# A change to a kernel

A Trainium2 kernel in raw Bass. Each change is traced through the code before it is run; then its result is given, and at the end why.

## The inputs

From the reference program:

~~~python
D_MODEL = 1024
BATCH = 1
SEQ = 128
DEPTH = 2
DEC_BATCH = 1
DEC_SEQ = 512
PAST_LEN = 128
GRID_W = 64
HEAD_DIM = 64
AXIS_DIM = HEAD_DIM // 2
GQA_HEADS = 8
GQA_KV_HEADS = 2
DIFF_HEADS = 4
FOURIER_GROUPS = 4
FOURIER_GROUP_DIM = 128
FOURIER_WIDTH = FOURIER_GROUPS * FOURIER_GROUP_DIM
GQA_WIDTH = GQA_HEADS * HEAD_DIM
GQA_KV_WIDTH = GQA_KV_HEADS * HEAD_DIM
DIFF_QK_WIDTH = DIFF_HEADS * 2 * HEAD_DIM
DIFF_V_WIDTH = DIFF_HEADS * 2 * HEAD_DIM
N_BRANCHES = 3
IN_WIDTH = (FOURIER_WIDTH + GQA_WIDTH + 2 * GQA_KV_WIDTH + 2 * DIFF_QK_WIDTH
            + DIFF_V_WIDTH + N_BRANCHES * D_MODEL)
N_EXPERTS = 16
N_EXPERT_GROUPS = 4
EXPERTS_PER_GROUP = N_EXPERTS // N_EXPERT_GROUPS
TOP_K = 2
D_EXPERT = 256
ROPE_THETA = 10000.0
Q_BLOCK = 128
EPS = 1e-6
kernel_name = 'hybrid_fourier_gqa_diffattn_moe_prefix_dit_step'
F32 = jnp.float32
~~~

The reference program's inputs, by name, type and shape:

~~~text
x_prompt: float32 [1, 128, 1024]
x_sample: float32 [1, 512, 1024]
cache_gqa_k: float32 [1, 2, 128, 2, 64]
cache_gqa_v: float32 [1, 2, 128, 2, 64]
cache_diff_k: float32 [1, 2, 128, 4, 2, 64]
cache_diff_v: float32 [1, 2, 128, 4, 128]
c: float32 [1, 1024]
c_ctx: float32 [1024]
norm1_g: float32 [2, 1024]
w_mod: float32 [2, 1024, 6144]
b_mod: float32 [2, 6144]
w_in: float32 [2, 1024, 5888]
gqa_q_norm: float32 [2, 64]
gqa_k_norm: float32 [2, 64]
diff_lambda: float32 [2, 4, 64]
diff_subln_g: float32 [2, 128]
w_fourier: float32 [2, 512, 1024]
w_gqa_o: float32 [2, 512, 1024]
w_diff_o: float32 [2, 512, 1024]
w_out: float32 [2, 1024, 1024]
norm2_g: float32 [2, 1024]
w_router: float32 [1024, 16]
router_bias: float32 [16]
w_e_gate: float32 [2, 16, 1024, 256]
w_e_up: float32 [2, 16, 1024, 256]
w_e_down: float32 [2, 16, 256, 1024]
final_norm_g: float32 [1024]
~~~

## The kernel

This version passes the check below. Parts that the changes do not touch are left out, as marked.

~~~python
from contextlib import ExitStack
import numpy as np
import concourse.bass as bass
from concourse import mybir
F32 = mybir.dt.float32
F32R = mybir.dt.float32r
ALU = mybir.AluOpType
ACT = mybir.ActivationFunctionType
AX = mybir.AxisListType
P = 128
D = 1024
KD = D // P
DEPTH = 2
N_PROMPT, N_SAMPLE, N_PAST = 128, 512, 128
TOK = N_PROMPT + N_SAMPLE
TT = TOK // P
HALF = TOK // 2
KEYS = N_PAST + N_SAMPLE
HD = 64
QH, KVH, DH = 8, 2, 4
FG, FGD = 4, 128
BW = 512
IN_COLS = 2816
WC = 256
# ... lines 25 to 28 left out
CH_QG, CH_KVG, CH_QD, CH_KD, CH_VD, CH_GATE = 2, 4, 5, 7, 9, 11
# ... lines 30 to 32 left out
I32 = mybir.dt.int32
N_OVER = (2 * TOK - NE) // P
# ... lines 35 to 40 stand in the diff
        ctx.enter_context(nc.allow_non_contiguous_dma(reason="small strided loads"))
        base = (nc.sbuf_base + 63) // 64 * 64
        def at(name, shape, off, dt=F32):
            assert name not in names and off % 32 == 0
            names.add(name)
            return nc.alloc_sbuf_tensor_at(name, shape, dt, offset=base + off)
        K = 1024
# ... lines 48 to 53 left out
        cond_T = at("cond_T", [P, KD, 2], o + 1024)
        mod_T = [at(f"mod_T{i}", [P, 48, 2], off) for i, off in enumerate((o + 1088, o + 3072))]
# ... lines 56 to 62 left out
        wr = at("wr", [P, (KD + 1) * NE], o + 2304)
        bias_bc = at("bias_bc", [P, NE], o + 3456)
# ... lines 65 to 74 stand in the diff
        def pair(n):
            return psum[:, 2 * (n % 4):2 * (n % 4) + 2, :]
        def flat(n):
            return pair(n).rearrange("p a b -> p (a b)")
# ... lines 79 to 83 left out
        h_rows = nc.dram_tensor("h_rows", (SLOTS, D), F32, kind="Internal").ap()
        y_rows = nc.dram_tensor("y_rows", (SLOTS, D), F32, kind="Internal").ap()
        s_small = sem("small_loaded")
        s_store = sem("stores_done")
        s_rows0 = sem("h_rows_cleared")
# ... lines 89 to 106 left out
        def rstd_of(dve, st, var, rstd):
            dve.wait_ge(st[1], KD)
            dve.tensor_scalar(var[:, :].rearrange("p (a b) -> p a b", a=2), pair(3)[:, :, 0:HALF],
                              1.0 / D, EPS, ALU.mult, ALU.add).then_inc(st[2], 1)
# ... lines 111 to 135 left out
        def add_gated(dve, f, src, gate, done):
            parts = ((0, 0, 0, P), (1, 0, P, HALF), (1, 1, 0, HALF))
            for s, hf, c0, c1 in parts:
                xs = x_T[:, f, hf * HALF + c0:hf * HALF + c1]
                ins = dve.scalar_tensor_tensor(out=xs, in0=src[:, hf, c0:c1], scalar=gate[:, f, s:s + 1], in1=xs,
                                               op0=ALU.mult, op1=ALU.add)
            ins.then_inc(done, 1)
# ... lines 143 to 153 left out
        def setup_act_loads(act):
# ... lines 155 to 157 left out
            act.dma_start(row_sum[:, :], a["c_row_sum"]).then_inc(s_k, 16)
# ... lines 159 to 179 left out
        def setup_dve(dve):
            dve.wait_ge(s_c1, 1)
            dve.tensor_tensor(cond_u[:, :], cond_r[:, :], cond_s[:, :], ALU.mult).then_inc(s_c2, 1)
            for kc in range(KD):
                dve.wait_ge(s_xt, kc + 1)
                dve.tensor_copy(x_T[:, kc, :], flat(kc % 3)[:, 0:TOK]).then_inc(s_xe, 1)
            dve.wait_ge(s_c3, 1)
            dve.tensor_copy(cond_T[:, :, :], flat(3)[:, 0:2 * KD].rearrange("p (k s) -> p k s", s=2)).then_inc(s_c4, 1)
            dve.wait_ge(s_xe, KD)
            dve.wait_ge(s_c4, 1)
        MC = 2 * D // 512
        MB2 = 2 * D // P
        wm = [at(f"wm{i}", [P, KD, 512], Z + 56 * K + 16 * K * i if i < 3 else 40 * K) for i in range(4)]
# ... lines 193 to 196 left out
        lam_pr = at("lam_pr", [P, 2, HD], T + 3 * K // 2)
        lam_s = at("lam_s", [P, 2], T + 2 * K)
# ... lines 199 to 207 stand in the diff
        m_0, m_c, m_mm, m_ev, m_tr, m_cp, m_done, m_l, m_sg, s_row, s_lay = (sem(x) for x in (
            "cond_pad_cleared", "cond_pad_ready", "mod_product", "mod_evacuated", "mod_turned", "mod_kept", "mod_done", "lambda_step",
            "subln_gain", "gain_rows_loaded", "layer_small_loaded"))
        M = Z
        raw = [at(f"raw{i}", [P, KD, WC], M + 8 * K * i) for i in range(2)]
        whi = [at(f"whi{i}", [P, KD, WC], M + 16 * K + 8 * K * i, F32R) for i in range(2)]
        wlo = [at(f"wlo{i}", [P, KD, WC], M + 32 * K + 8 * K * i, F32R) for i in range(2)]
        M += 48 * K
        pw = [at(f"pw{i}", [P, 4, WC], M + 4 * K * i) for i in range(2)]
# ... lines 217 to 270 left out
        t_s, t_max, t_exp, t_p, t_tr, t_pt, t_pv, t_o, t_l = (sem(x) for x in (
# ... lines 272 to 295 left out
        n_x = {r: n for n, r in enumerate(turned)}
# ... lines 297 to 300 left out
        att = [("g", hp, t) for hp in range(QH // 2) for t in range(TT)]
        att += [("d", h, t) for h in range(DH) for t in range(TT)]
# ... lines 303 to 312 stand in the diff
        def k_slice(i, m, c0, c1):
            kind, h, t = att[i]
            return k_T[HD * m:HD * m + HD, h // 2 if kind == "g" else 2 + h, c0:c1]
        def key_tiles(t):
# ... lines 317 to 324 stand in the diff
        gu_raw = [at(f"xw_gu_raw{i}", [P, 2, KD, DE], Z + 16 * K * i) for i in range(2)]
        gu_lo = [at(f"xw_gu_lo{i}", [P, 2, KD, DE], Z + 32 * K + 16 * K * i, F32R) for i in range(2)]
        gu_hi = [at(f"xw_gu_hi{i}", [P, 2, KD, DE], Z + 80 * K - 16 * K * i, F32R) for i in range(2)]
        d_raw = [at(f"xw_d_raw{i}", [P, 2, D], Z + 96 * K + 8 * K * i) for i in range(3)]
# ... lines 329 to 336 left out
        before = at("before", [P, P], Z + 143 * K + 256)
# ... lines 338 to 343 left out
        sums = at("route_sums", [P, 3 * P], RT)
# ... lines 345 to 386 left out
        def keep_turned(act, f):
            act.wait_ge(k_t, f + 1)
            act.activation(h_tok[:, :, :].rearrange("p t (l c h) -> p t l c h", l=KD, c=KD)[:, :, :, f, :],
                           flat(2 - 2 * (f % 2))[:, 0:TOK].rearrange("p (t h l) -> p t l h", t=TT, l=KD), ACT.Copy).then_inc(k_a, 1)
# ... lines 391 to 412 left out
        tiles = []
# ... lines 414 to 426 left out
        for layer in range(DEPTH):
            first, last = layer == 0, layer == DEPTH - 1
# ... lines 429 to 434 left out
            with nc.Block() as block:
                @block.sync
                def _(sp):
# ... lines 438 to 441 left out
                    def stream(i):
                        if i >= 2 + ahead:
                            sp.wait_ge(w_lo, i - 1 - ahead)
                        if i < N_WIN:
                            src = w_in[:, :, i * WC:(i + 1) * WC]
                        elif i < N_WIN + 12:
                            m, b = divmod(i - N_WIN, 3)
                            c0 = IN_COLS + b * D + m * WC
                            src = w_in[:, :, c0:c0 + WC]
                        else:
                            m = i - N_WIN - 12
                            src = w_out[:, :, m * WC:(m + 1) * WC]
                        sp.dma_start(raw[i % 2][:, :, :], src).then_inc(w_ld[i % 2], 16)
                    def load_mod0(j):
                        sp.dma_start(wm[j][:, :, :], w_mod[:, :, j * 512:(j + 1) * 512]).then_inc(m_ld[j], 16)
# ... lines 457 to 484 left out
                    def load_rest(k):
# ... lines 486 to 492 left out
                        l, c0 = rest_columns(k)
                        w = a["w_mod"][l].rearrange("(k p) n -> p k n", p=P)[:, :, c0:c0 + WC]
                        sp.dma_start(wm_rest[b][:, :, :], w).then_inc(m2_ld[b], 16)
# ... lines 496 to 500 left out
                    for n in range(12):
                        m, b = divmod(n, 3)
                        if n == 0:
                            sp.wait_ge(t_pv, NA)
                            sp.wait_ge(t_o, NA)
                            if first:
                                sp.wait_ge(m2_cp, 3)
                        if n >= 2:
                            sp.wait_ge(g_pfull, 2 * (n - 1))
                        sp.dma_start(pw[n % 2][:, :, :], w_br[b][:, :, m * WC:(m + 1) * WC]).then_inc(p_ld[n % 2], 16)
# ... lines 511 to 516 left out
                    if first:
                        sp.wait_ge(s_rows0, 16)
                @block.gpsimd
                def _(pool):
                    if first:
                        pool.memset(wr[:, KD * NE:(KD + 1) * NE], 0.0)
                        pool.memset(eps[:, :], EPS)
                        pool.memset(cond_pad[:, :, :], 0.0).then_inc(m_0, 1)
# ... lines 525 to 546 left out
                def _(act):
# ... lines 548 to 586 left out
                    for n, u in enumerate(units):
# ... lines 588 to 591 left out
                        elif u[0] == "ab":
                            act.activation(ab[:, u[1] % 2, :], flat(n)[:, 0:6 * P], ACT.Copy).then_inc(s_free, 1)
                            if u[1] in (1, 2):
                                hi(u[1] + 1)
                        elif u[0] == "y":
                            act.activation(y_T[:, u[1], 0:P], pair(n)[:, 0, 0:P], ACT.Copy)
                            act.activation(y_T[:, u[1], P:TOK], pair(n)[:, 1, :], ACT.Copy).then_inc(s_free, 1)
# ... lines 599 to 601 left out
                        elif u[0] == "z":
# ... lines 603 to 607 left out
                            if c == CH_KVG:
                                act.activation(v_tok[:, key_tile(t), 0:P], flat(n)[:, P:2 * P], ACT.Copy)
                                act.activation(z_s[:, i % 4, 0:P], flat(n)[:, 0:P], ACT.Copy).then_inc(s_free, 1)
                            elif c >= CH_VD:
                                c0 = P + (c - CH_VD) * WC
                                act.activation(v_tok[:, key_tile(t), c0:c0 + WC], flat(n)[:, 0:WC], ACT.Copy).then_inc(s_free, 1)
                            else:
                                if c in (CH_KD, CH_KD + 1) and t == 0:
                                    c0 = (c - CH_KD) * WC
                                    act.activation(k_out_d[:, c0:c0 + WC], flat(n)[:, 0:WC], ACT.Copy)
                                act.activation(z_s[:, i % 4, :], flat(n)[:, 0:WC], ACT.Copy).then_inc(s_free, 1)
# ... lines 619 to 627 left out
                            if t == TT - 1 and c + 2 <= CH_GATE + (0 if first else 1):
                                hi(c + 2)
                        else:
                            c, t = u[1:]
                            kt = key_tile(t)
                            src = flat(n)[:, 0:WC].rearrange("p (c k) -> p c k", c=2)
                            if c in (CH_QG, CH_QG + 1, CH_QD, CH_QD + 1):
                                q0 = 2 * (c - CH_QG) if c < CH_QD else 4 + 2 * (c - CH_QD)
                                act.activation(q_T[:, q0:q0 + 2, t * P:(t + 1) * P], src, ACT.Copy,
                                               scale=SCALE).then_inc(s_free, 1)
# ... lines 638 to 654 stand in the diff
                    def keep_T(i):
                        n, w = (2 if att[i][0] == "g" else 1), keys_of(i)
                        act.wait_ge(t_tr, i + 1)
                        if i == 0:
                            act.wait_ge(w_lo, N_WIN + (1 if first else 2) - ahead)
# ... lines 660 to 663 left out
                    for i in range(NA + 2):
                        if i < NA:
# ... lines 666 to 668 left out
                    act.wait_ge(t_o, NA)
                    for j in range(TT * DH):
# ... lines 671 to 673 left out
                        act.activation(prob[:, j % 4, 0:P], od[:, t, h, :], ACT.Square,
                                       accum_out=od_ss[:, j:j + 1]).then_inc(d_sq, 1)
                    act.wait_ge(d_1, 1)
                    act.activation(od_r[:, :], od_ss[:, :], ACT.Sqrt).then_inc(d_2, 1)
                    if first:
                        hi(N_WIN + 1)
                    for m in range(4):
                        for b in range(3):
                            for fc in range(2):
# ... lines 683 to 686 left out
                                act.activation(sig_m[:, g % 2, :].rearrange("p (a b) -> p a b", a=2),
                                               pair(g % 2)[:, :, 0:HALF], ACT.Sigmoid).then_inc(g_sig, 1)
                            if (m, b) == (0, 0):
                                for h in range(DH):
                                    act.wait_ge(d_t, h + 1)
# ... lines 692 to 697 stand in the diff
                            act.wait_ge(g_acc, 4 * (m + 1))
                            act.activation(mg_hi[:, 2 * m + fc, :], mg[:, fc, :], ACT.Copy).then_inc(g_hi, 1)
                    act.wait_ge(g_pfull, 24)
                    for s in range(2):
                        for kc in range(KD):
                            ins = act.activation(diag[:, s, kc, :], ident[:, :], ACT.Copy, scale=shift2[:, kc, s:s + 1])
                    ins.then_inc(c_dg, 1)
                    for f in range(KD):
# ... lines 706 to 710 left out
                        if 1 <= f <= 4:
                            s, hf = divmod(f - 1, 2)
                            act.wait_ge(c_sh, f)
                            act.activation(shift_row[:, s, :].rearrange("p (l m) -> p l m", l=KD)[:, :, hf * 64:(hf + 1) * 64],
# ... lines 715 to 717 left out
                def _(dve):
                    def scaled_gain(mul, col, g0):
                        return dve.scalar_tensor_tensor(
                            out=mul[:, :, :], in0=mods[:, col:col + 8, :], scalar=1.0,
                            in1=gain_T[:, g0:g0 + 8].unsqueeze(2).to_broadcast([P, KD, 2]), op0=ALU.add, op1=ALU.mult)
# ... lines 723 to 729 stand in the diff
                        dve.tensor_copy(gain_1[:, :], psum[:, 4, 64:80])
                        dve.tensor_copy(bias_T[:, :, :], psum[:, 4, 0:P].rearrange("p (l c) -> p l c", l=DEPTH)[:, :, 16:64]).then_inc(m_cp, 1)
                        dve.wait_ge(m_cp, 2)
                        dve.wait_ge(m_tr, MC)
                        dve.tensor_tensor(mods[:, 0:MB2, :], psum[:, 5, 0:2 * MB2].rearrange("p (c s) -> p c s", s=2),
                                          bias_T[:, 0, 0:MB2].unsqueeze(2).to_broadcast([P, MB2, 2]), ALU.add).then_inc(m_cp, 1)
                        dve.wait_ge(m_cp, 3)
                    scaled_gain(mul1, 8, 0).then_inc(m_done, 1)
                    if first:
# ... lines 739 to 743 left out
                    dve.tensor_reduce(lam_s[:, :], lam_pr[:, :, :], AX.X, ALU.add).then_inc(m_l, 1)
# ... lines 745 to 762 left out
                    def step(ins):
                        n_rope[0] += 1
                        ins.then_inc(s_r, 1)
                        dve.wait_ge(s_r, n_rope[0])
                    n_sqrt = 0
                    for i, (c, t) in enumerate(turned):
# ... lines 769 to 778 left out
                        if is_gqa(c):
                            dve.wait_ge(s_vs, 3 * n_sqrt + 1)
                            dve.tensor_reduce(z_ss[:, 0:nh], z_q[:, 0:w].rearrange("p (h d) -> p h d", d=HD),
                                              AX.X, ALU.add).then_inc(s_vs, 1)
                            dve.wait_ge(s_vs, 3 * n_sqrt + 2)
                            dve.tensor_scalar(z_v[:, 0:nh], z_ss[:, 0:nh], 1.0 / HD, EPS, ALU.mult, ALU.add).then_inc(s_vs, 1)
# ... lines 785 to 790 left out
                        if c == CH_KVG:
                            dst = z_r[:, i % 4, :].rearrange("p (h u d) -> p h u d", h=2, u=2)
# ... lines 793 to 805 left out
                        for hb in range(2):
                            s_bc = sin[:, :, hb, :].unsqueeze(1).to_broadcast([P, nh, 2, 16])
# ... lines 808 to 812 left out
                        if c == CH_KVG:
                            step(dve.tensor_tensor(outs[0], outs[0], tv, ALU.add))
                            dve.tensor_copy(outs[1], outs[0]).then_inc(s_rope, 1)
                        else:
                            dve.tensor_tensor(outs[0], outs[0], tv, ALU.add).then_inc(s_rope, 1)
                    def maxima(i):
# ... lines 819 to 825 stand in the diff
                        dve.wait_ge(t_exp, 2 * i + 2)
                        dve.reciprocal(small[:, r, 4:6], small[:, s:s + 2, 1]).then_inc(t_l, 1)
                        dve.wait_ge(t_l, n_inv + 1)
                        if att[i][0] == "g":
                            for m in range(2):
                                ins = dve.tensor_scalar(prob_of(i, m), prob_of(i, m), small[:, r, 4 + m:5 + m], None, ALU.mult)
                            ins.then_inc(t_p, 1)
                            return n_inv + 1
                        dve.scalar_tensor_tensor(out=small[:, r, 6:7], in0=small[:, s, 1:2], scalar=neg_lam[:, 0:1],
                                                 in1=small[:, r, 5:6], op0=ALU.mult, op1=ALU.mult).then_inc(t_l, 1)
                        dve.wait_ge(t_l, n_inv + 2)
# ... lines 837 to 842 stand in the diff
                            dve.wait_ge(s_store, 16 * 4)
                        dve.wait_ge(t_pv, i + 1)
                        if kind == "g":
# ... lines 846 to 859 stand in the diff
                            keep_o(i - 4)
                        if i < NA:
                            maxima(i)
                        if 1 <= i < NA + 1:
                            n_inv = normalise(i - 1, n_inv)
                    if first:
                        dve.wait_ge(t_o, NA)
                    scaled_gain(mul2, 32, 8).then_inc(m2_cp, 1)
                    if first:
# ... lines 869 to 877 stand in the diff
                    dve.reciprocal(od_ss[:, :], od_r[:, :]).then_inc(d_1, 1)
                    dve.wait_ge(d_1, 2)
                    for h in range(DH):
                        rs = od_ss[:, :].rearrange("p (t h) -> p t h", h=DH)[:, :, h]
                        dve.tensor_tensor(od[:, :, h, :], od[:, :, h, :], rs.unsqueeze(2).to_broadcast([P, TT, P]),
                                          ALU.mult).then_inc(d_3, 1)
                    n_acc = 0
                    for m in range(4):
                        for b in range(3):
                            for fc in range(2):
                                g = 6 * m + 2 * b + fc
                                if g == 0:
                                    dve.wait_ge(d_t, DH)
                                dve.wait_ge(g_sig, g + 1)
                                dve.wait_ge(g_pfull, g + 1)
                                src = pair(2 + g % 2)[:, :, 0:HALF]
                                sg = sig_m[:, g % 2, :].rearrange("p (a b) -> p a b", a=2)
                                if b == 0:
                                    if m >= 1:
                                        dve.wait_ge(g_lo, 2 * m)
                                    dst = mg[:, fc, :]
                                else:
                                    dst = mg_t[:, :]
                                dve.tensor_tensor(dst.rearrange("p (a b) -> p a b", a=2), src, sg, ALU.mult).then_inc(g_pfree, 1)
                                if b > 0:
                                    dve.wait_ge(g_pfree, g + 1)
                                    dve.tensor_tensor(mg[:, fc, :], mg[:, fc, :], mg_t[:, :], ALU.add).then_inc(g_acc, 1)
# ... lines 905 to 911 left out
                    dve.tensor_reduce(swr[:, :, :], sw[:, :, :, :], AX.X, ALU.add).then_inc(c_sw, 1)
                    for f in range(KD):
# ... lines 914 to 921 left out
                        if f == KD - 2:
                            dve.wait_ge(c_pe, 1)
                            dve.tensor_copy(crow[:, 0, :], psum[:, 7, 0:NE])
                            dve.tensor_copy(crow[:, 1:TT, :], psum[:, 7, NE:2 * NE].unsqueeze(1).to_broadcast([P, TT - 1, NE])).then_inc(c_sw, 1)
                @block.tensor
                def _(pe):
                    def turn_mod(j):
                        pe.wait_ge(m_ev, j + 1)
# ... lines 930 to 936 stand in the diff
                        for kc in range(KD):
                            sum_squares(pe, n1, sq_mix, kc)
                        pe.wait_ge(s_row, 16 * 3 * DEPTH)
                        pe.transpose(psum[:, 4, 0:P], row_in[:, :], ident[:, :])
                        pe.wait_ge(m_c, 1)
                        for j in range(MC):
                            pe.wait_ge(m_ld[j], 16)
                            if j >= 2:
# ... lines 945 to 951 stand in the diff
                                turn_mod(j - 1)
                        turn_mod(MC - 1)
                    pe.wait_ge(m_done, 1)
                    def feature_major(dst, i, fc, mv_hi, mv_lo, waits=None):
                        for kc in range(KD):
# ... lines 957 to 959 left out
                            mm = mm_split(pe, [dst[:, 0, 0:HALF], dst[:, 1, 0:HALF]],
                                          whi[i % 2][:, kc, cs], wlo[i % 2][:, kc, cs],
                                          [mv_hi[:, kc, 0:HALF], mv_hi[:, kc, HALF:TOK]],
# ... lines 963 to 976 left out
                    for n, u in enumerate(units):
# ... lines 978 to 1020 left out
                        else:
# ... lines 1022 to 1024 left out
                            for q in range(2):
                                mm = pe.transpose(flat(n)[:, q * P:(q + 1) * P], z_r[:, i % 4, q * P:(q + 1) * P], ident[:, :])
                            mm.then_inc(s_full, 1)
                    def scores(i):
                        if i >= 1:
# ... lines 1030 to 1040 stand in the diff
                        pe.wait_ge(t_p, i + 1)
                        if i >= 1:
                            pe.wait_ge(t_pt, i)
                        for m in range(2 if att[i][0] == "g" else 1):
                            for j in range(len(key_tiles(att[i][2]))):
                                mm = pe.transpose(turned_probs[:, m, j * P:(j + 1) * P], prob_of(i, m)[:, j * P:(j + 1) * P],
                                                  ident[:, :])
# ... lines 1048 to 1054 stand in the diff
                        kind, h, t = att[i]
                        tiles = key_tiles(t)
# ... lines 1057 to 1061 left out
                        for j, kt in enumerate(tiles):
# ... lines 1063 to 1066 left out
                                    mm = pe.matmul(psum[HD * m:HD * m + HD, 7, 384:512], v_tok[:, kt, v0:v0 + HD],
                                                   prob_T[i % 2][:, m, j, :], start=st, stop=sp_)
# ... lines 1069 to 1082 stand in the diff
                        if i < NA:
                            scores(i)
                        if 2 <= i < NA + 2:
# ... lines 1086 to 1088 left out
                    def turn_diff():
                        for h in range(DH):
# ... lines 1091 to 1098 left out
                        pe.wait_ge(d_k, DH)
                    pe.wait_ge(t_exp, 2 * NA)
                    pe.wait_ge(t_pt, NA)
                    pe.wait_ge(t_o, NA)
                    if first:
                        turn_rest().then_inc(t_pv, 1)
                    pe.wait_ge(m2_cp, 3 if first else 1)
# ... lines 1106 to 1128 left out
                    def route_sums(f):
                        pe.wait_ge(r_x, f + 1)
                        pe.wait_ge(r_q, f + 1)
                        for q in range(4):
                            c0, w = ((0, 3 * P), (3 * P, 2 * P))[q // 2]
# ... lines 1134 to 1138 left out
                    for f in range(KD):
# ... lines 1140 to 1146 left out
                        feature_major(pair(f % 3), i, f % 2, mg_hi, mg_lo, g_lo if f == 0 else None).then_inc(o_full, 1)
                        if f >= 1:
                            route_sums(f - 1)
                        if 1 <= f <= 4:
                            s, hf = divmod(f - 1, 2)
# ... lines 1152 to 1163 left out
                def _(sp):
                    src = {"g": a["w_e_gate"][layer], "u": a["w_e_up"][layer], "d": a["w_e_down"][layer]}
# ... lines 1166 to 1170 left out
                    def load(i, r, dst, done):
                        kind, e = tiles[i]
                        if kind == "s":
                            sp.dma_start(dst, src[r][e].rearrange("(p k) n -> p k n", p=P)).then_inc(done, 16)
# ... lines 1175 to 1190 left out
                    def load_h(i):
                        sp.wait_ge(x_th, max(i - 1, 1))
                        sp.dma_start(h_sel[i % 2][:, :], h_rows[row0(i):row0(i) + P, :]).then_inc(h_ld[i % 2], 16)
# ... lines 1194 to 1213 left out
                    if not last:
                        sp.wait_ge(x_lo["g"], N_TILES)
                        sp.wait_ge(x_lo["u"], N_TILES)
                        w_in = a["w_in"][layer + 1].rearrange("(k p) n -> p k n", p=P)
                        for c in range(2):
                            sp.dma_start(raw[c][:, :, :], w_in[:, :, c * WC:(c + 1) * WC]).then_inc(nx_ld[c], 16)
# ... lines 1220 to 1223 left out
                    if last:
                        for t in range(TT):
# ... lines 1226 to 1229 left out
                            dst = a["y_prompt"][0] if t == 0 else a["y_sample"][0, (t - 1) * P:t * P, :]
                            sp.dma_start(dst, y_tok[:, t, :]).then_inc(f_s, 16)
                        sp.wait_ge(f_s, 16 * TT)
                @block.gpsimd
                def _(pool):
                    pool.wait_ge(r_st, ROW_STEPS)
                    if first:
                        pool.wait_ge(s_rows0, 16)
# ... lines 1238 to 1243 left out
                    pool.wait_ge(y_st[0], 16 * ((N_TILES + 1) // 2))
                    pool.wait_ge(y_st[1], 16 * (N_TILES // 2))
# ... lines 1246 to 1259 left out
                def _(act):
# ... lines 1261 to 1291 left out
                    act.activation(std_t[:, 3:TT], turned_sums[:, 0:2, 96], ACT.Sqrt, bias=eps[:, :], scale=1.0 / D).then_inc(r_sd, 1)
# ... lines 1293 to 1317 left out
                    if not last:
                        act.wait_ge(x_lo["u"], N_TILES - 1)
# ... lines 1320 to 1337 left out
                    else:
                        for s in range(TT + 3):
                            if s + 1 < TT:
                                scale_a(s + 1)
                            if 2 <= s < TT + 2:
# ... lines 1343 to 1346 left out
                                act.activation(sq_f[:, :], flat(2 + t % 2)[:, :], ACT.Square, accum_out=f_ss[:, t:t + 1]).then_inc(e_sq, 1)
                            if 3 <= s < TT + 2:
                                t = s - 3
                                act.wait_ge(e_rstd, t + 1)
                                act.activation(y_tok[:, t, :], flat(2 + t % 2)[:, :], ACT.Copy, scale=f_rs[:, t:t + 1]).then_inc(f_sc, 1)
# ... lines 1352 to 1356 left out
                def _(dve):
# ... lines 1358 to 1374 left out
                    def finish_rows(t):
                        s = int(t > 0)
                        dve.scalar_tensor_tensor(out=h_tok[:, t, :], in0=h_tok[:, t, :], scalar=rs2[:, t:t + 1], in1=shift_row[:, s, :],
                                                 op0=ALU.mult, op1=ALU.add).then_inc(k_d, 1)
# ... lines 1379 to 1430 left out
                    for t in range(TT):
                        ins = dve.tensor_scalar(pick[:, t, :], iota_1[:, :], key_0[:, t:t + 1], None, ALU.is_equal)
                    ins.then_inc(k_pk, 1)
# ... lines 1434 to 1499 left out
                    if not last:
                        dve.wait_ge(x_gu, N_TILES)
# ... lines 1502 to 1505 left out
                    for t in range(TT + 4):
                        if t < TT:
                            dve.wait_ge(m_za, t + 1)
                            dve.scalar_tensor_tensor(out=y_ab[t][:, 0, :], in0=y_ab[t][:, 1, :], scalar=w_ab[:, 1, t:t + 1],
                                                     in1=y_ab[t][:, 0, :], op0=ALU.mult, op1=ALU.add).then_inc(m_zb, 1)
# ... lines 1511 to 1513 left out
                        if 1 <= t < TT + 1:
                            dve.wait_ge(m_zt, t)
                            s, cols = int(t > 1), slice((t - 1) * P, t * P)
                            for f in range(KD):
                                ins = dve.scalar_tensor_tensor(
                                    out=x_T[:, f, cols], in0=flat((t - 1) % 2)[:, f * P:(f + 1) * P], scalar=gate2[:, f, s:s + 1],
                                    in1=x_T[:, f, cols], op0=ALU.mult, op1=ALU.add)
                            ins.then_inc(x_step, 1)
                        if last and 2 <= t < TT + 2:
                            dve.wait_ge(e_sq, t - 1)
                            dve.tensor_scalar(f_v[:, t - 2:t - 1], f_ss[:, t - 2:t - 1], 1.0 / D, EPS, ALU.mult, ALU.add).then_inc(e_var, 1)
# ... lines 1525 to 1529 left out
                    else:
                        dve.wait_ge(e_sum, TT)
                        dve.tensor_scalar(var_mix[:, 0:P], psum[:, 5, 0:P], 1.0 / D, EPS, ALU.mult, ALU.add).then_inc(e_var, 1)
                        dve.tensor_scalar(var_mix[:, P:TOK], psum[:, 6, :], 1.0 / D, EPS, ALU.mult, ALU.add).then_inc(e_var, 1)
# ... lines 1534 to 1536 left out
                def _(pe):
# ... lines 1538 to 1565 left out
                    def gate_up(i):
                        dst = psum[:, i % 2, :]
# ... lines 1568 to 1580 left out
                    def down(i):
                        pe.wait_ge(x_ak, i + 1)
                        pe.wait_ge(d_ld[i % 3], 16 * (i // 3 + 1))
                        for hf in range(2):
                            if i >= 1:
                                pe.wait_ge(x_y1 if hf else x_y0, i)
# ... lines 1587 to 1619 left out
                    pe.wait_ge(x_y0, N_TILES)
                    pe.wait_ge(x_y1, N_TILES)
# ... lines 1622 to 1649 left out
            clear()
def constants():
# ... lines 1652 to 1658 stand in the diff
    c["c_route"] = np.concatenate([(e[None, :] < e[:, None]).astype(f).ravel(), NE - 1.0 - e, e * 1.0,
                                   np.arange(N_OVER) * 1.0, np.arange(1, TT) * P + 0.5]).astype(f)
    c["c_zero"] = np.zeros((P, D), f)
    c["c_iota"] = np.arange(1, P + 1).astype(f)
    c["c_before"] = np.triu(np.ones((P, P), f), 1)
    c["c_lambda"] = np.array([[x, 1.0 - x] for x in init], f)
    def dft(n):
        k = np.arange(n)
        ang = 2 * np.pi * ((k[:, None] * k[None, :]) % n) / n
        return np.cos(ang), -np.sin(ang)
# ... lines 1669 to 1707 left out
~~~

## The check

Each version is built for the chip and then run in the instruction-level simulator with its race detector on. The run must end, and the outputs must be finite and agree with the reference within bounds. A version can fail by a data race, a semaphore race, a deadlock, NaN or inf, wrong values, a read of memory that it has not written, or a refusal by the build. The simulator fills memory that was never written with NaN and refuses most reads of bytes that still belong to an earlier tile.

## Change 1, to the kernel above

~~~diff
--- before.py
+++ after.py
@@ -35,6 +35,8 @@
 N_TILES = NE + N_OVER
 SLOTS = N_TILES * P
 OVER_SKIP = 64
+GROUP = 10
+PAD = 2 * GROUP - 2
 def build(nc, a, debug=None):
     names = set()
     with ExitStack() as ctx:
@@ -65,10 +67,10 @@
         tie = at("tie", [P, 4, 4], o + 3520)
         small = at("small_stats", [P, 6, 8], o + 2880)
         eps = at("eps", [P, 1], o + 1664)
-        od_ss_row = at("od_ss_and_row_sum", [P, TT * DH + 2], o + 3584)
-        od_ss, row_sum = od_ss_row[:, 0:TT * DH], od_ss_row[:, TT * DH:TT * DH + 2]
-        od_r = at("od_r", [P, TT * DH], o + 3680)
-        Z = o + 3776
+        od_ss_row = at("od_ss_and_row_sum", [P, TT * DH + 2 * GROUP], o + 3584)
+        od_ss, row_sum = od_ss_row[:, 0:TT * DH], od_ss_row[:, TT * DH:TT * DH + 2 * GROUP]
+        od_r = at("od_r", [P, TT * DH], o + 3744)
+        Z = o + 3840
         Z = (Z + 63) // 64 * 64
         LIMIT = nc.sbuf_usable_end - base
         psum = ctx.enter_context(nc.psum_tensor("psum", [P, 8, 512], F32))
@@ -199,9 +201,9 @@
         lam_e = at("lam_e", [P, 2], T + 2 * K + 32)
         lam_d = at("lam_d", [P, 1], T + 2 * K + 64)
         sub_raw = at("sub_raw", [P, 1], T + 2 * K + 96)
-        cond_pad = at("cond_pad", [P, KD, 32], Z + 54 * K)
-        bias_T = at("bias_T", [P, DEPTH, 48], Z + 55 * K)
-        gain_1 = at("gain_next", [P, 16], Z + 55 * K + 512)
+        cond_pad = at("cond_pad", [P, KD, PAD + 32], Z + 54 * K)
+        bias_T = at("bias_T", [P, DEPTH, 48], Z + 55 * K + 576)
+        gain_1 = at("gain_next", [P, 16], Z + 55 * K + 960)
         mod_rows2 = at("mod_rows2", [P, WC], Z + 53 * K)
         m2_ld, m2_cp = [sem(f"wmod_rest_loaded{i}") for i in range(3)], sem("mod_rest_kept")
         m_ld = [sem(f"wmod_loaded{i}") for i in range(4)]
@@ -303,10 +305,13 @@
         NA = len(att)
         N_REST = 4 * D // WC
         N_UNITS = N_REST + 6 * D // WC
-        assert N_UNITS == NA
+        assert N_UNITS == NA and NA % GROUP == 0
         wm_rest = [at(f"wm_rest{i}", [P, KD, WC], Z + off * K) for i, off in enumerate((8, 16, 32))]
         def rest_columns(k):
             return (0, 2 * D + k * WC) if k < N_REST else (1, (k - N_REST) * WC)
+        def group_parts(k0):
+            split = min(max(N_REST - k0, 0), GROUP)
+            return [(u0, u1) for u0, u1 in ((0, split), (split, GROUP)) if u1 > u0]
         def q_slice(i, m):
             kind, h, t = att[i]
             return q_T[HD * m:HD * m + HD, h if kind == "g" else 4 + h, t * P:(t + 1) * P]
@@ -317,8 +322,9 @@
             return [5] if t == 0 else [0, 1, 2, 3, 4]
         def keys_of(i):
             return P * len(key_tiles(att[i][2]))
+        score_words = psum[:, 0:3, :].rearrange("p a b -> p (a b)")[:, 0:2 * KEYS].rearrange("p (m w) -> p m w", m=2)
         def scores_view(i, m):
-            return flat(m)[:, 0:P] if att[i][2] == 0 else pair(m)[:, :, 0:HALF]
+            return score_words[:, m, 0:keys_of(i)]
         def prob_of(i, m):
             return prob[:, 2 * (i % 3) + m, 0:keys_of(i)]
         turned_probs = psum[:, 4:8, :].rearrange("p a b -> p (a b)")[:, 0:1792].rearrange("p (m w) -> p m w", m=2)
@@ -638,17 +644,12 @@
                             else:
                                 k0 = 0 if c == CH_KVG else 2 + 2 * (c - CH_KD)
                                 act.activation(k_T[:, k0:k0 + 2, kt * P:(kt + 1) * P], src, ACT.Copy).then_inc(s_free, 1)
-                    if first:
-                        act.dma_start(h_rows.rearrange("(t p) d -> p t d", p=P),
-                                      a["c_zero"].unsqueeze(1).to_broadcast([P, N_TILES, D])).then_inc(s_rows0, 16)
                     def exps(i):
                         if i >= 3:
                             act.wait_ge(t_tr, i - 2)
                         for m in range(2):
                             act.wait_ge(t_max, 2 * i + m + 1)
                             dst = prob_of(i, m)
-                            if att[i][2] > 0:
-                                dst = dst.rearrange("p (a b) -> p a b", a=2)
                             s = 2 * (i % 3) + m
                             act.activation(dst, scores_view(i, m), ACT.Exp, bias=small[:, s, 0:1],
                                            accum_out=small[:, s, 1:2]).then_inc(t_exp, 1)
@@ -692,6 +693,9 @@
                                     act.wait_ge(m_sg, 1)
                                     act.activation(q_T[:, 4 + h, :], flat(h % 2)[:, 0:TOK], ACT.Copy,
                                                    scale=sub_gain[:, 0:1]).then_inc(d_k, 1)
+                            if first and (m, b) == (0, 2):
+                                act.dma_start(h_rows.rearrange("(t p) d -> p t d", p=P),
+                                              a["c_zero"].unsqueeze(1).to_broadcast([P, N_TILES, D])).then_inc(s_rows0, 16)
                             if N_WIN + 3 * m + b + 2 < N_STREAM:
                                 hi(N_WIN + 3 * m + b + 2)
                         for fc in range(2):
@@ -723,7 +727,7 @@
                     if first:
                         setup_dve(dve)
                         dve.wait_ge(m_0, 1)
-                        dve.tensor_copy(cond_pad[:, :, 0:2], cond_T[:, :, :]).then_inc(m_c, 1)
+                        dve.tensor_copy(cond_pad[:, :, PAD:PAD + 2], cond_T[:, :, :]).then_inc(m_c, 1)
                         rstd_of(dve, n1, var_mix, rstd_mix)
                         dve.wait_ge(m_tr, 1)
                         dve.tensor_copy(gain_T[:, :], psum[:, 4, 0:16]).then_inc(m_cp, 1)
@@ -819,7 +823,7 @@
                         dve.wait_ge(t_s, i + 1)
                         for m in range(2):
                             dve.tensor_reduce(small[:, 2 * (i % 3) + m, 0:1], scores_view(i, m),
-                                              AX.X if att[i][2] == 0 else AX.XY, ALU.max, negate=True).then_inc(t_max, 1)
+                                              AX.X, ALU.max, negate=True).then_inc(t_max, 1)
                     n_inv = 0
                     def normalise(i, n_inv):
                         s, r = 2 * (i % 3), i % 6
@@ -837,6 +841,15 @@
                         dve.scalar_tensor_tensor(out=prob_of(i, 0), in0=prob_of(i, 1), scalar=small[:, r, 6:7],
                                                  in1=prob_of(i, 0), op0=ALU.mult, op1=ALU.add).then_inc(t_p, 1)
                         return n_inv + 2
+                    def keep_mods(k0):
+                        src = psum[:, 7, 256:256 + 4 * GROUP].rearrange("p (q u s) -> p u q s", q=2, s=2)
+                        for u0, u1 in group_parts(k0):
+                            l, c0 = rest_columns(k0 + u0)
+                            c1 = c0 // P + 2 * (u1 - u0)
+                            ins = dve.tensor_tensor(mod_T[l][:, c0 // P:c1, :].rearrange("p (u q) s -> p u q s", q=2), src[:, u0:u1, :, :],
+                                                    bias_T[:, l, c0 // P:c1].rearrange("p (u q) -> p u q", q=2).unsqueeze(3)
+                                                    .to_broadcast([P, u1 - u0, 2, 2]), ALU.add)
+                        return ins
                     def keep_o(i):
                         kind, h, t = att[i]
                         if att[i] == ("d", 0, 0):
@@ -846,14 +859,10 @@
                             ins = dve.tensor_copy(q_T[:, h, t * P:(t + 1) * P], psum[:, 7, 384:512])
                         else:
                             ins = dve.tensor_scalar(od[:, t, h, :], psum[:, 7, 384:512], small[:, i % 6, 4:5], None, ALU.mult)
-                        if first and i >= 1:
-                            l, c0 = rest_columns(i - 1)
-                            c = c0 // P
-                            src = psum[:, 7, 256:260].rearrange("p (c s) -> p c s", s=2)
-                            ins = dve.tensor_tensor(mod_T[l][:, c:c + 2, :], src,
-                                                    bias_T[:, l, c:c + 2].unsqueeze(2).to_broadcast([P, 2, 2]), ALU.add)
-                        if first:
-                            ins = dve.tensor_copy(mod_rows2[:, :], psum[:, 7, 0:WC])
+                        if first and i >= 1 and i % GROUP == 0:
+                            ins = keep_mods(i - GROUP)
+                        if first and i % GROUP == GROUP - 1:
+                            ins = dve.tensor_copy(mod_rows2[:, :], psum[:, 3, 0:WC])
                         ins.then_inc(t_o, 1)
                     for i in range(NA + 4):
                         if i >= 4:
@@ -869,9 +878,7 @@
                         dve.wait_ge(m2_cp, 1)
                         dve.tensor_copy(gain_T[:, :], gain_1[:, :]).then_inc(m2_cp, 1)
                         dve.wait_ge(t_pv, NA + 1)
-                        l, c0 = rest_columns(NA - 1)
-                        dve.tensor_tensor(mod_T[l][:, c0 // P:c0 // P + 2, :], psum[:, 7, 256:260].rearrange("p (c s) -> p c s", s=2),
-                                          bias_T[:, l, c0 // P:c0 // P + 2].unsqueeze(2).to_broadcast([P, 2, 2]), ALU.add).then_inc(m2_cp, 1)
+                        keep_mods(NA - GROUP).then_inc(m2_cp, 1)
                     dve.wait_ge(d_sq, TT * DH)
                     dve.tensor_scalar(od_ss[:, :], od_ss[:, :], 1.0 / (2 * HD), EPS, ALU.mult, ALU.add).then_inc(d_1, 1)
                     dve.wait_ge(d_2, 1)
@@ -930,7 +937,7 @@
                         for q in range(4):
                             c = 4 * j + q
                             mm = pe.matmul(psum[:, 5, 2 * c:2 * c + 2], mod_rows[:, j % 2, q * P:(q + 1) * P],
-                                           row_sum[:, :], start=True, stop=True)
+                                           row_sum[:, 0:2], start=True, stop=True)
                         mm.then_inc(m_tr, 1)
                     if first:
                         setup_pe(pe)
@@ -945,7 +952,7 @@
                                 pe.wait_ge(m_ev, j - 1)
                             for kc in range(KD):
                                 q = kc % 4
-                                mm = pe.matmul(psum[32 * q:32 * q + 32, j % 2, :], cond_pad[:, kc, :], wm[j][:, kc, :],
+                                mm = pe.matmul(psum[32 * q:32 * q + 32, j % 2, :], cond_pad[:, kc, PAD:PAD + 32], wm[j][:, kc, :],
                                                start=(kc < 4), stop=(kc >= 4))
                             mm.then_inc(m_mm, 1)
                             if j >= 1:
@@ -1030,11 +1037,12 @@
                             pe.wait_ge(t_exp, 2 * i)
                         if att[i][2] == 0:
                             for m in range(2):
-                                mm = pe.matmul(flat(m)[:, 0:P], q_slice(i, m), k_slice(i, m, 5 * P, 6 * P), start=True, stop=True)
+                                mm = pe.matmul(scores_view(i, m), q_slice(i, m), k_slice(i, m, 5 * P, 6 * P), start=True, stop=True)
                         else:
                             for hf in range(2):
-                                for m in range(2):
-                                    mm = pe.matmul(pair(m)[:, hf, 0:HALF], q_slice(i, m), k_slice(i, m, hf * HALF, (hf + 1) * HALF),
+                                for m, cut in enumerate((512, 512 - P)):
+                                    c0, c1 = ((0, cut), (cut, KEYS))[hf]
+                                    mm = pe.matmul(scores_view(i, m)[:, c0:c1], q_slice(i, m), k_slice(i, m, c0, c1),
                                                    start=True, stop=True)
                         mm.then_inc(t_s, 1)
                     def turn(i):
@@ -1048,7 +1056,8 @@
                         mm.then_inc(t_tr, 1)
                     def turn_rest():
                         for q in range(2):
-                            mm = pe.matmul(psum[:, 7, 256 + 2 * q:258 + 2 * q], mod_rows2[:, q * P:(q + 1) * P],
+                            c0 = 256 + 2 * GROUP * q
+                            mm = pe.matmul(psum[:, 7, c0:c0 + 2 * GROUP], mod_rows2[:, q * P:(q + 1) * P],
                                            row_sum[:, :], start=True, stop=True)
                         return mm
                     def values(i):
@@ -1069,14 +1078,15 @@
                             else:
                                 mm = pe.matmul(psum[:, 7, 384:512], prob_T[i % 2][:, 0, j, :],
                                                v_tok[:, kt, P + h * P:P + (h + 1) * P], start=st, stop=sp_)
-                        if first and i >= 1:
-                            mm = turn_rest()
                         if first:
+                            j = i % GROUP
+                            if i >= 1 and j == 0:
+                                turn_rest()
                             pe.wait_ge(m2_ld[i % 3], 16 * (i // 3 + 1))
                             for kc in range(KD):
                                 q = kc % 4
-                                mm = pe.matmul(psum[32 * q:32 * q + 32, 7, 0:WC], cond_pad[:, kc, :],
-                                               wm_rest[i % 3][:, kc, :], start=(kc < 4), stop=(kc >= 4))
+                                mm = pe.matmul(psum[32 * q:32 * q + 32, 3, 0:WC], cond_pad[:, kc, PAD - 2 * j:PAD - 2 * j + 32],
+                                               wm_rest[i % 3][:, kc, :], start=(j == 0 and kc < 4), stop=(j == GROUP - 1 and kc >= 4))
                         mm.then_inc(t_pv, 1)
                     pe.wait_ge(s_free, len(units))
                     for i in range(NA + 3):
@@ -1652,7 +1662,7 @@
     f = np.float32
     c = {"c_ident": np.eye(P, dtype=f), "c_ones": np.ones((P, P), f)}
     j = np.arange(4)
-    c["c_row_sum"] = np.array([[float(p % 32 == s) for s in range(2)] for p in range(P)], f)
+    c["c_row_sum"] = np.array([[float(p % 32 == s) for s in range(2 * GROUP)] for p in range(P)], f)
     c["c_tie"] = np.where(j[None, :] < j[:, None], f(0), np.finfo(f).tiny).astype(f)
     init = [0.8 - 0.6 * np.exp(-0.3 * l) for l in range(DEPTH)]
     e = np.arange(NE)
~~~

### Trace

1. The hunks in order.
 - Constants: `GROUP = 10`, `PAD = 18`.
 - `od_ss_row` grows to 40 words; `row_sum` becomes 20 columns; `od_r` and `Z` move up.
 - `cond_pad` becomes [P, 8, 50]; `bias_T` and `gain_1` move.
 - Assertion `NA % GROUP == 0`, new `group_parts`.
 - `score_words`: both score maps packed in PSUM banks 0 to 2; `scores_view` becomes one run.
 - The `h_rows` clear (ACT DMA, `s_rows0`) moves from before attention to (m, b) = (0, 2); `exps` loses its rearrange.
 - The `cond_pad` copy goes to columns 18 and 19; `maxima` reduces over X.
 - New `keep_mods`; `keep_o` keeps modulation rows once per ten items, from bank 3.
 - The tail calls `keep_mods(NA - GROUP)`; `turn_mod` uses `row_sum[:, 0:2]`; setup products use `PAD`.
 - `scores` cuts at 512 and 384; `turn_rest` writes 20 columns per half; `values` accumulates in bank 3 over ten items.
 - `c_row_sum` has 20 columns.

2. Layout. `od_ss_row` is 40 words, 160 bytes: o+3584 to o+3744. `od_r` is 80 bytes, to o+3824, and Z starts at o+3840 or above. `cond_pad` is 8·50·4 = 1600 bytes from Z+54K, ending at Z+55K+576. `bias_T` is 384 bytes, ending at +960; `gain_1` is 64 bytes, ending at Z+56K, where `wm0` starts. `mod_rows2` is 1024 bytes from Z+53K. All new offsets divide by 32. The shared 48K to 56K range is later used by `pw`, whose loads wait on `t_pv`, `t_o` and `m2_cp` 3, so the envelope is unchanged. Growth of Z is about 64 bytes; the limit sum cannot be formed.

3. Do the shifted stationary slices put each unit in its own rows? `cond_pad[:, kc, PAD - 2 * j:PAD - 2 * j + 32]`: j=0 reads 18:50, with the condition at rows 0 and 1. j=4 reads 10:42, rows 8 and 9. j=9 reads 0:32, rows 18 and 19. All other columns hold the pool memset's zeros, ordered by `dve.wait_ge(m_0, 1)`. Each slice is inside 50 columns and written before use by `m_c`. Closed.

4. Does the long accumulation in bank 3 hold? For i=0, kc 0 to 3 start one quadrant each and kc 4 to 7 add. For i=1 to 8 nothing starts; at i=9, kc 4 to 7 stop. By the Trainium skill's PSUM page, a start clears bits per bank and written quadrant, so the four column tiles do not disturb each other. Scores now end at word 1280, bank 2 column 256. Turned probabilities end at word 1536 of banks 4 to 7, which is the end of bank 6. Bank 3 is private, and the projection units have left it by `pe.wait_ge(s_free, len(units))`.

5. Hand-over of the group. `keep_o(9)` waits `t_pv` 10, copies bank 3 to `mod_rows2`, and increments `t_o` to 10. `values(10)` calls `turn_rest` and restarts bank 3. Its entry wait is in left-out lines 1057 to 1061, which are unchanged; the earlier code needed the same `t_o` order for the same buffer at every i. `keep_o(10)` reads 7[256:296] after `t_pv` 11. At the end, PE waits `t_o` 40, calls `turn_rest().then_inc(t_pv, 1)`, and DVE waits `t_pv` 41. `m2_cp` still makes three steps. No count is off.

6. Indices of `keep_mods`. `turn_rest` half q writes 256+20q to 276+20q, and column 2u+s sums partitions with p%32 = 2u+s. The view `(q u s)` matches. k0=0 gives units 0 to 10 of layer 0. k0=10 has split 6, so (0,6) in layer 0 and (6,10) in layer 1. k0=20 and 30 have split 0. Destination chunks are 16:36, 36:48, then 0:8, 8:28, 28:48. All 32 and 48 chunks are covered. `mul2` reads mods 32:40 after `t_o` reaches NA, when chunks to 48 are kept by `keep_o(20)`. One PSUM tensor input per DVE instruction is legal.

7. `h_rows` clear. ACT issues it at (0, 2); SP's and Pool's waits for `s_rows0` 16 come at the end of the block or in the next one. ACT's own progress up to (0, 2) needs none of those waits. Closed.

8. Score matmul sizes. m=0 starts at word 0: [0:512] is bank 0, [512:640] is bank 1 columns 0:128. m=1 starts at word 640: [0:384] is bank 1 columns 128:512, [384:640] is bank 2 columns 0:256. No product crosses a bank. The starts in bank 1 clear bits only, and neither product accumulates, so the values survive.

9. Bank 1 now holds parts of both maps. Can two engines be in it together? DVE runs, per item, `dve.tensor_reduce(small[:, 2 * (i % 3) + m, 0:1], scores_view(i, m),` for m=0 (banks 0, 1), increments `t_max` to 2i+1, then goes on to m=1 (banks 1, 2) with no wait. ACT does `act.wait_ge(t_max, 2 * i + m + 1)` with m=0, satisfied at 2i+1, then reads `scores_view(i, 0)`: banks 0 and 1. For item 1 (t=1) ACT passes at `t_max` 3, while DVE's m=1 reduction is due. Nothing orders DVE's read of bank 1 [128:512] with ACT's read of bank 1 [0:128], on all 128 partitions. In the earlier layout m=0 was banks 0 and 1 and m=1 banks 2 and 3, so the same semaphores sufficed.

10. Is read against read harmless? The Trainium skill's PSUM page says that ScalarE-read with VectorE-read on one bank and quadrant raises `PSUM_COLLISION`, disjoint columns included, and that semaphores should guard by bank. Timing may help: DVE takes bank 1 first, in about 384 elements, or 400 ns plus start-up. ACT reaches bank 1 after 512 elements, about 427 ns plus start-up. The two may just miss each other, but no semaphore holds that. For t=0 items the maps lie in banks 0 and 1 separately, so only 32 of 40 items are exposed.

11. A second conflict in the same bank. The issue order is m0/bank 0, m1/bank 1, m0/bank 1, m1/bank 2. `q_slice(i, m)` starts at partition 64m, so the adjacent middle products use different row tiles and both write bank 1, all quadrants. The same page says that different row tiles may not access one bank at the same time and that software must order them. The removed lines gave each of the four products its own bank. Queue order is the only order here.

12. Weighing. Layout, sums, accumulation and semaphore counts hold. The packing of scores into two and a half banks leaves bank 1 shared by ACT and DVE with no order, and by two row tiles on PE; both first arise at item 1 of layer 0. The bytes are disjoint, so a checker that compares bytes only would let the version through with right values. The forecast is a PSUM bank conflict in bank 1 between the exponential of map 0 and the maximum of map 1, with real doubt about how strictly reads of one bank are judged.

Verdict before the run: it fails with a data race (chance of passing: 45 in 100).

### Result

The version failed with a data race.

~~~text
PsumBankConflict: PSUM bank conflict (core 0): PE WRITE(psum) and the earlier PE WRITE(psum) both use PSUM bank 1, partitions 0-31, and nothing orders them: the earlier instruction is PE instruction #1513 and engine PE is only synchronized with PE instructions through #1511. PSUM collision: two Tensor Engine matmuls from different row tiles (stationary operands at SBUF partitions 64 and 0, tiling mode 64x128) write the same PSUM bank quadrant (partitions 0-127 and 0-127) without ordering. The PE array runs different row tiles of one tiling mode concurrently; on trn2 this is NRT error 1004 (PSUM_COLLISION) at 4 or more fp32 columns per matmul and silently wrong sums at 1-2 columns.
Prior Instruction I-4328 :  PE Matmult out=[dt.float32@psum_set+640:[[4096, 128], [1, 384]]] in=[dt.float32@k_T_101_set+294912:[[4608, 64], [1, 384]], dt.float32@q_T_100_set+327808:[[5120, 64], [1, 128]]] start_tensor_calc=True stop_tensor_calc=True tile_size=(64, 128) tile_position=(64, 0) 
Current Instruction I-4329 :  PE Matmult out=[dt.float32@psum_set+512:[[4096, 128], [1, 128]]] in=[dt.float32@k_T_101_set+512:[[4608, 64], [1, 128]], dt.float32@q_T_100_set+128:[[5120, 64], [1, 128]]] start_tensor_calc=True stop_tensor_calc=True tile_size=(64, 128) tile_position=(0, 0) 
~~~

## Trying a fix

Step 11: I-4328 is map 1's 384 words at 640, row tile 64; I-4329 is map 0's 128 words at 512, row tile 0; both hit bank 1. A PE semaphore must separate them. Step 9's ACT/DVE overlap there also needs ordering; both cures keep bank 3 private.

~~~diff
--- before.py
+++ after.py
@@ -324,4 +324,5 @@
             return P * len(key_tiles(att[i][2]))
         score_words = psum[:, 0:3, :].rearrange("p a b -> p (a b)")[:, 0:2 * KEYS].rearrange("p (m w) -> p m w", m=2)
+        t_bank = sem("score_bank_written")
         def scores_view(i, m):
             return score_words[:, m, 0:keys_of(i)]
@@ -649,5 +650,5 @@
                             act.wait_ge(t_tr, i - 2)
                         for m in range(2):
-                            act.wait_ge(t_max, 2 * i + m + 1)
+                            act.wait_ge(t_max, 2 * i + 2)
                             dst = prob_of(i, m)
                             s = 2 * (i % 3) + m
@@ -1043,6 +1044,10 @@
                                 for m, cut in enumerate((512, 512 - P)):
                                     c0, c1 = ((0, cut), (cut, KEYS))[hf]
+                                    if (hf, m) == (1, 0):
+                                        pe.wait_ge(t_bank, i - i // TT)
                                     mm = pe.matmul(scores_view(i, m)[:, c0:c1], q_slice(i, m), k_slice(i, m, c0, c1),
                                                    start=True, stop=True)
+                                    if (hf, m) == (0, 1):
+                                        mm.then_inc(t_bank, 1)
                         mm.then_inc(t_s, 1)
                     def turn(i):
~~~

Map 1's bank-1 product increments `t_bank`, and map 0's waits for it: `i - i // TT` counts exactly the items with t > 0. ACT now waits for both maxima, while the next maxima follow both exponentials through `t_exp` and `t_s`. No cycle arises. Remaining risks are one more semaphore, which `clear()` likely resets like those made by `sem`, and a later fault in the grouped bank-3 sums that the first stop hid. Chance of passing: 80 in 100.

The patched version passed the check.

The run confirms the patched version on this check, though it was not run on a chip. It cures the PE conflict with a real order. The ACT wait was not tested alone, so it is not proven needed by the check. It gives up the overlap of map 0's exponential with map 1's maximum, for t=0 items too, whose maps share no bank. The reset of `t_bank` between the layers rests on left-out lines, those behind `sem` and `clear()`; only the passing run speaks for it. "A PE semaphore must separate them" is too strong: separate banks would also do.

## Why change 1 failed

The deciding rule comes from the message and the Trainium skill's PSUM page: different row tiles may not access one bank at the same time, and software must order them. Before the change, `pair(m)[:, hf, 0:HALF]` gave each of the four products its own bank. A chip would be harmed: the page measures error 1004 at four or more columns per matmul.

The trace in hindsight. Step 11 decided it.

Step 12 is false in its headline pair, "between the exponential of map 0 and the maximum of map 1". The reported pair is two PE writes. At item 1 they also come first, because DVE waits `t_s` and ACT waits `t_max` behind them.

The ACT and DVE sharing of bank 1 in steps 9 and 10 follows from the code and the skill page, but no run shows it. The patched version orders that pair through `t_max`, so whether the checker refuses it remains open.

Step 5 leaned on left-out lines for the entry wait of `values`.

To carry over. When PSUM outputs share a bank, list for each bank every matmul with its operands' start partition: writes from two different row tiles of one tiling mode into one bank and quadrant need an order beyond the PE queue, even for disjoint columns.
